# Ordering of ScalarE's sum-of-squares pass (`d_sq`) for the dilated branch's q and k blocks, and its shared junk buffer

A Trainium2 kernel in raw Bass, reviewed for correctness before it was run.

## The reference

~~~python
import math
import jax, jax.numpy as jnp
from jax import lax
import numpy as np
D_MODEL = 1024
BATCH = 1
SEQ = 256
DEPTH = 2
RMS_EPS = 1e-6
ROPE_THETA = 10000.0
ATTN_Q_BLOCK = 128
MLA_HEADS = 4
MLA_NOPE_DIM = 128
MLA_ROPE_DIM = 64
MLA_V_DIM = 128
MLA_QK_DIM = MLA_NOPE_DIM + MLA_ROPE_DIM
MLA_Q_RANK = 384
MLA_KV_RANK = 256
MLA_WIDTH = MLA_HEADS * MLA_V_DIM
DN_HEADS = 4
DN_HEAD_DIM = 128
DN_WIDTH = DN_HEADS * DN_HEAD_DIM
DN_CONV = 4
DN_CHUNK = 64
DIL_WINDOWS = (128, 512, 2048)
DIL_DILATIONS = (1, 4, 16)
DIL_GROUPS = 3
DIL_HEADS_PER_GROUP = 4
DIL_HEAD_DIM = 128
DIL_QKV_WIDTH = DIL_GROUPS * DIL_HEADS_PER_GROUP * DIL_HEAD_DIM
DIL_WIDTH = DIL_HEADS_PER_GROUP * DIL_HEAD_DIM
DIL_BLOCK = 128
N_BRANCHES = 3
BRANCH_WIDTH = 512
IN_SPLITS = (MLA_Q_RANK, MLA_KV_RANK + MLA_ROPE_DIM, MLA_WIDTH,
             3 * DN_WIDTH, DN_HEADS, DN_HEADS, DN_WIDTH,
             3 * DIL_QKV_WIDTH, DIL_WIDTH,
             N_BRANCHES * D_MODEL)
IN_WIDTH = (MLA_Q_RANK + MLA_KV_RANK + MLA_ROPE_DIM + MLA_WIDTH
            + 3 * DN_WIDTH + 2 * DN_HEADS + DN_WIDTH
            + 3 * DIL_QKV_WIDTH + DIL_WIDTH + N_BRANCHES * D_MODEL)
kernel_name = "hybrid_mla_gdn_dilated_gated_merge"
def rms_norm(x, g):
    xf = x.astype(jnp.float32)
    y = xf * lax.rsqrt(jnp.mean(xf * xf, axis=-1, keepdims=True) + RMS_EPS)
    return (y * g.astype(jnp.float32)).astype(x.dtype)
def l2_normalize(x):
    return x * lax.rsqrt(jnp.sum(x * x, axis=-1, keepdims=True) + 1e-6)
def rope_tables(positions, dim):
    inv_freq = 1.0 / (ROPE_THETA ** (jnp.arange(0, dim, 2, dtype=jnp.float32) / dim))
    ang = positions.astype(jnp.float32)[..., None] * inv_freq
    return jnp.cos(ang), jnp.sin(ang)
def apply_rope(x, cos, sin):
    half = x.shape[-1] // 2
    xf = x.astype(jnp.float32)
    x1, x2 = xf[..., :half], xf[..., half:]
    c, s = cos[:, :, None, :], sin[:, :, None, :]
    return jnp.concatenate([x1 * c - x2 * s, x2 * c + x1 * s], axis=-1).astype(x.dtype)
def split_last(t, sizes):
    cuts, acc = [], 0
    for size in sizes[:-1]:
        acc += size
        cuts.append(acc)
    return jnp.split(t, cuts, axis=-1)
def causal_depthwise_conv(x, w):
    k = w.shape[0]
    return lax.conv_general_dilated(
        x, w[:, None, :].astype(x.dtype), window_strides=(1,), padding=[(k - 1, 0)],
        dimension_numbers=('NWC', 'WIO', 'NWC'), feature_group_count=x.shape[-1])
def causal_block_attention(q, k, v, scale):
    B, S, H, dk = q.shape
    dv = v.shape[-1]
    nb = S // ATTN_Q_BLOCK
    q_blocks = jnp.moveaxis(q.reshape(B, nb, ATTN_Q_BLOCK, H, dk), 1, 0)
    k_pos = jnp.arange(S)
    def one_block(args):
        q_blk, blk = args
        s = jnp.einsum('bqhd,bkhd->bhqk', q_blk, k, preferred_element_type=jnp.float32) * scale
        q_pos = blk * ATTN_Q_BLOCK + jnp.arange(ATTN_Q_BLOCK)
        s = jnp.where(k_pos[None, :] <= q_pos[:, None], s, -jnp.inf)
        p = jax.nn.softmax(s, axis=-1)
        return jnp.einsum('bhqk,bkhd->bqhd', p.astype(v.dtype), v)
    o = lax.map(one_block, (q_blocks, jnp.arange(nb)))
    return jnp.moveaxis(o, 0, 1).reshape(B, S, H, dv)
def mla_branch(q_lat, kv_lat, cos, sin, q_a_norm_g, w_q_b, kv_a_norm_g, w_kv_b, q_norm_g, k_norm_g):
    B, S, _ = q_lat.shape
    q = jnp.einsum('bsr,re->bse', rms_norm(q_lat, q_a_norm_g), w_q_b).reshape(B, S, MLA_HEADS, MLA_QK_DIM)
    c_kv, k_pe = kv_lat[..., :MLA_KV_RANK], kv_lat[..., MLA_KV_RANK:]
    kv = jnp.einsum('bsr,re->bse', rms_norm(c_kv, kv_a_norm_g), w_kv_b).reshape(B, S, MLA_HEADS, MLA_NOPE_DIM + MLA_V_DIM)
    k_nope, v = kv[..., :MLA_NOPE_DIM], kv[..., MLA_NOPE_DIM:]
    q_nope = rms_norm(q[..., :MLA_NOPE_DIM], q_norm_g[:MLA_NOPE_DIM])
    q_pe = apply_rope(rms_norm(q[..., MLA_NOPE_DIM:], q_norm_g[MLA_NOPE_DIM:]), cos, sin)
    k_nope = rms_norm(k_nope, k_norm_g[:MLA_NOPE_DIM])
    k_pe = apply_rope(rms_norm(k_pe, k_norm_g[MLA_NOPE_DIM:])[:, :, None, :], cos, sin)
    q_full = jnp.concatenate([q_nope, q_pe], axis=-1)
    k_full = jnp.concatenate([k_nope, jnp.broadcast_to(k_pe, (B, S, MLA_HEADS, MLA_ROPE_DIM))], axis=-1)
    o = causal_block_attention(q_full, k_full, v, MLA_QK_DIM ** -0.5)
    return o.reshape(B, S, MLA_WIDTH)
def chunk_gated_delta_rule(q, k, v, g, beta):
    B, S, H, dk = q.shape
    dv = v.shape[-1]
    C = DN_CHUNK
    N = S // C
    def chunks(t):
        t = jnp.moveaxis(t, 2, 1)
        return t.reshape(B, H, N, C, *t.shape[3:])
    q, k, v, g, beta = (chunks(t) for t in (q, k, v, g, beta))
    gc = jnp.cumsum(g, axis=-1)
    idx = jnp.arange(C)
    incl = idx[:, None] >= idx[None, :]
    strict = idx[:, None] > idx[None, :]
    decay = jnp.exp(jnp.where(incl, gc[..., :, None] - gc[..., None, :], -jnp.inf))
    k_beta = k * beta[..., None]
    lower = jnp.where(strict, jnp.einsum('bhncd,bhnmd->bhncm', k_beta, k) * decay, 0.0)
    rhs = jnp.concatenate([v * beta[..., None], k_beta * jnp.exp(gc)[..., None]], axis=-1)
    sol = lax.linalg.triangular_solve(lower + jnp.eye(C, dtype=lower.dtype), rhs, left_side=True, lower=True)
    u, w = sol[..., :dv], sol[..., dv:]
    qk = jnp.einsum('bhncd,bhnmd->bhncm', q, k) * decay
    def step(state, inp):
        q_i, k_i, u_i, w_i, gc_i, qk_i = inp
        v_new = u_i - jnp.einsum('bhcd,bhde->bhce', w_i, state)
        o_i = (jnp.einsum('bhcd,bhde->bhce', q_i * jnp.exp(gc_i)[..., None], state)
               + jnp.einsum('bhcm,bhme->bhce', qk_i, v_new))
        g_last = gc_i[..., -1:]
        state = (state * jnp.exp(g_last)[..., None]
                 + jnp.einsum('bhcd,bhce->bhde', k_i * jnp.exp(g_last - gc_i)[..., None], v_new))
        return state, o_i
    xs = tuple(jnp.moveaxis(t, 2, 0) for t in (q, k, u, w, gc, qk))
    state0 = jnp.zeros((B, H, dk, dv), jnp.float32)
    _, o = lax.scan(step, state0, xs)
    o = jnp.moveaxis(o, 0, 2).reshape(B, H, S, dv)
    return jnp.moveaxis(o, 1, 2)
def gated_deltanet_branch(qkv, a, b, conv_w, a_log, dt_bias, out_norm_g):
    B, S, _ = qkv.shape
    mixed = jax.nn.silu(causal_depthwise_conv(qkv, conv_w)).astype(jnp.float32)
    q, k, v = jnp.split(mixed, 3, axis=-1)
    q = l2_normalize(q.reshape(B, S, DN_HEADS, DN_HEAD_DIM)) * (DN_HEAD_DIM ** -0.5)
    k = l2_normalize(k.reshape(B, S, DN_HEADS, DN_HEAD_DIM))
    v = v.reshape(B, S, DN_HEADS, DN_HEAD_DIM)
    beta = jax.nn.sigmoid(b.astype(jnp.float32))
    g = -jnp.exp(a_log.astype(jnp.float32)) * jax.nn.softplus(a.astype(jnp.float32) + dt_bias.astype(jnp.float32))
    o = chunk_gated_delta_rule(q, k, v, g, beta)
    return rms_norm(o, out_norm_g).astype(qkv.dtype).reshape(B, S, DN_WIDTH)
def dilated_window_attention(q, k, v, window, dilation):
    B, S, H, hd = q.shape
    reach = window // dilation
    L = S // dilation
    nb = -(-L // DIL_BLOCK)
    Lp = nb * DIL_BLOCK
    def to_blocks(t):
        t = jnp.swapaxes(t.reshape(B, L, dilation, H, hd), 1, 2)
        t = jnp.pad(t, ((0, 0), (0, 0), (0, Lp - L), (0, 0), (0, 0)))
        return t.reshape(B, dilation, nb, DIL_BLOCK, H, hd)
    def with_previous(t):
        prev = jnp.pad(t[:, :, :-1], ((0, 0), (0, 0), (1, 0), (0, 0), (0, 0), (0, 0)))
        return jnp.concatenate([prev, t], axis=3)
    qb = to_blocks(q)
    kb = with_previous(to_blocks(k))
    vb = with_previous(to_blocks(v))
    s = jnp.einsum('bgnqhd,bgnkhd->bgnhqk', qb, kb, preferred_element_type=jnp.float32) * (hd ** -0.5)
    qi = jnp.arange(DIL_BLOCK)[:, None]
    kc = jnp.arange(2 * DIL_BLOCK)[None, :]
    dist = DIL_BLOCK + qi - kc
    band = (dist >= 0) & (dist <= reach)
    has_prev = (jnp.arange(nb) > 0)[:, None, None] | (kc >= DIL_BLOCK)[None]
    valid = band[None] & has_prev
    s = jnp.where(valid[:, None], s, -jnp.inf)
    m = jnp.max(s, axis=-1, keepdims=True)
    e = jnp.exp(s - m)
    den = jnp.sum(e, axis=-1)
    o = jnp.einsum('bgnhqk,bgnkhd->bgnqhd', e, vb.astype(jnp.float32)) / jnp.swapaxes(den, -1, -2)[..., None]
    lse = jnp.swapaxes(m[..., 0] + jnp.log(den), -1, -2)
    def from_blocks(t):
        t = t.reshape(B, dilation, Lp, *t.shape[4:])[:, :, :L]
        return jnp.swapaxes(t, 1, 2).reshape(B, S, *t.shape[3:])
    return from_blocks(o), from_blocks(lse)
def dilated_branch(qkv, cos, sin, q_norm_g, k_norm_g):
    B, S, _ = qkv.shape
    n_heads = DIL_GROUPS * DIL_HEADS_PER_GROUP
    q, k, v = (t.reshape(B, S, n_heads, DIL_HEAD_DIM) for t in jnp.split(qkv, 3, axis=-1))
    q = apply_rope(rms_norm(q, q_norm_g), cos, sin)
    k = apply_rope(rms_norm(k, k_norm_g), cos, sin)
    grp = (B, S, DIL_GROUPS, DIL_HEADS_PER_GROUP, DIL_HEAD_DIM)
    q, k, v = q.reshape(grp), k.reshape(grp), v.reshape(grp)
    outs, lses = [], []
    for gi in range(DIL_GROUPS):
        o_g, lse_g = dilated_window_attention(q[:, :, gi], k[:, :, gi], v[:, :, gi], DIL_WINDOWS[gi], DIL_DILATIONS[gi])
        outs.append(o_g)
        lses.append(lse_g)
    wts = jax.nn.softmax(jnp.stack(lses, axis=0), axis=0)
    o = jnp.sum(wts[..., None] * jnp.stack(outs, axis=0), axis=0)
    return o.reshape(B, S, DIL_WIDTH).astype(qkv.dtype)
def hybrid_layer(x, cos_r, sin_r, cos_h, sin_h, norm_g, w_in, mla_q_a_norm_g, mla_w_q_b,
                 mla_kv_a_norm_g, mla_w_kv_b, mla_q_norm_g, mla_k_norm_g, dn_conv_w, dn_a_log,
                 dn_dt_bias, dn_out_norm_g, dil_q_norm_g, dil_k_norm_g, w_branch, w_out):
    B, S, _ = x.shape
    h = rms_norm(x, norm_g)
    proj = jnp.einsum('bsd,de->bse', h, w_in)
    (q_lat, kv_lat, z_a, dn_qkv, dn_a, dn_b, z_b, dil_qkv, z_c, gate_logits) = split_last(proj, IN_SPLITS)
    y_a = mla_branch(q_lat, kv_lat, cos_r, sin_r, mla_q_a_norm_g, mla_w_q_b, mla_kv_a_norm_g,
                     mla_w_kv_b, mla_q_norm_g, mla_k_norm_g)
    y_b = gated_deltanet_branch(dn_qkv, dn_a, dn_b, dn_conv_w, dn_a_log, dn_dt_bias, dn_out_norm_g)
    y_c = dilated_branch(dil_qkv, cos_h, sin_h, dil_q_norm_g, dil_k_norm_g)
    ys = jnp.stack([y_a * jax.nn.silu(z_a), y_b * jax.nn.silu(z_b), y_c * jax.nn.silu(z_c)], axis=2)
    branch_out = jnp.einsum('bsnc,ncd->bsnd', ys, w_branch)
    gates = jax.nn.sigmoid(gate_logits.reshape(B, S, N_BRANCHES, D_MODEL))
    mixed = jnp.sum(gates * branch_out, axis=2)
    return x + jnp.einsum('bsd,de->bse', mixed, w_out)
def setup_inputs(seed: int = 0) -> dict:
    key = jax.random.key(seed)
    ks = jax.random.split(key, 24)
    f32 = jnp.float32
    def normal(k, shape, fan_in):
        return jax.random.normal(k, shape, f32) * (fan_in ** -0.5)
    def gain(k, shape):
        return 1.0 + 0.02 * jax.random.normal(k, shape, f32)
    x = jax.random.normal(ks[0], (BATCH, SEQ, D_MODEL), f32)
    offsets = jax.random.randint(ks[1], (BATCH, 1), 0, 1024, dtype=jnp.int32)
    positions = jnp.arange(SEQ, dtype=jnp.int32)[None, :] + offsets
    dt = jnp.exp(jax.random.uniform(ks[14], (DEPTH, DN_HEADS), f32, math.log(1e-3), math.log(1e-1)))
    return {
        "x": x,
        "positions": positions,
        "norm_g": gain(ks[2], (DEPTH, D_MODEL)),
        "w_in": normal(ks[3], (DEPTH, D_MODEL, IN_WIDTH), D_MODEL),
        "mla_q_a_norm_g": gain(ks[4], (DEPTH, MLA_Q_RANK)),
        "mla_w_q_b": normal(ks[5], (DEPTH, MLA_Q_RANK, MLA_HEADS * MLA_QK_DIM), MLA_Q_RANK),
        "mla_kv_a_norm_g": gain(ks[6], (DEPTH, MLA_KV_RANK)),
        "mla_w_kv_b": normal(ks[7], (DEPTH, MLA_KV_RANK, MLA_HEADS * (MLA_NOPE_DIM + MLA_V_DIM)), MLA_KV_RANK),
        "mla_q_norm_g": gain(ks[8], (DEPTH, MLA_QK_DIM)),
        "mla_k_norm_g": gain(ks[9], (DEPTH, MLA_QK_DIM)),
        "dn_conv_w": normal(ks[10], (DEPTH, DN_CONV, 3 * DN_WIDTH), DN_CONV),
        "dn_a_log": jnp.log(jax.random.uniform(ks[11], (DEPTH, DN_HEADS), f32, 1.0, 16.0)),
        "dn_dt_bias": dt + jnp.log(-jnp.expm1(-dt)),
        "dn_out_norm_g": gain(ks[12], (DEPTH, DN_HEAD_DIM)),
        "dil_q_norm_g": gain(ks[13], (DEPTH, DIL_HEAD_DIM)),
        "dil_k_norm_g": gain(ks[15], (DEPTH, DIL_HEAD_DIM)),
        "w_branch": normal(ks[16], (DEPTH, N_BRANCHES, BRANCH_WIDTH, D_MODEL), BRANCH_WIDTH),
        "w_out": normal(ks[17], (DEPTH, D_MODEL, D_MODEL), D_MODEL),
    }
def reference(x, positions, norm_g, w_in, mla_q_a_norm_g, mla_w_q_b, mla_kv_a_norm_g, mla_w_kv_b,
              mla_q_norm_g, mla_k_norm_g, dn_conv_w, dn_a_log, dn_dt_bias, dn_out_norm_g,
              dil_q_norm_g, dil_k_norm_g, w_branch, w_out):
    cos_r, sin_r = rope_tables(positions, MLA_ROPE_DIM)
    cos_h, sin_h = rope_tables(positions, DIL_HEAD_DIM)
    for layer in range(DEPTH):
        x = hybrid_layer(x, cos_r, sin_r, cos_h, sin_h, norm_g[layer], w_in[layer],
                         mla_q_a_norm_g[layer], mla_w_q_b[layer], mla_kv_a_norm_g[layer],
                         mla_w_kv_b[layer], mla_q_norm_g[layer], mla_k_norm_g[layer],
                         dn_conv_w[layer], dn_a_log[layer], dn_dt_bias[layer], dn_out_norm_g[layer],
                         dil_q_norm_g[layer], dil_k_norm_g[layer], w_branch[layer], w_out[layer])
    return x
_drawn_inputs = setup_inputs
def setup_inputs(seed=0):
    import zlib
    import numpy as np
    out = dict(_drawn_inputs(seed))
    spreads = {}
    factors = {'norm_g': 3.564,
     'mla_q_a_norm_g': 8.0,
     'mla_kv_a_norm_g': 8.0,
     'mla_q_norm_g': 8.0,
     'mla_k_norm_g': 8.0,
     'dn_out_norm_g': 6.846,
     'dil_q_norm_g': 8.0,
     'dil_k_norm_g': 8.0}
    for name, (base, spread) in spreads.items():
        noise = np.random.default_rng([zlib.crc32(name.encode()), seed]).standard_normal(out[name].shape)
        drawn = base * np.exp(spread * noise) if base else spread * noise
        out[name] = __import__('jax').numpy.asarray(drawn.astype(out[name].dtype))
    for name, factor in factors.items():
        out[name] = (out[name] * factor).astype(out[name].dtype)
    return out
~~~

## The kernel before

This version failed with a data race:

~~~text
RaceCondition: Single-core race (core 0)
WRITE(dn) without proper synchronization with prior op WRITE(dn) which is Activation instruction #168, but this WRITE is only synchronized with Activation instructions through #151.
Prior Instruction I-5646 : ACT Activation wait:S[bank_free0]>=7 out=[dt.float32@dn_set+8704:[[10240, 128], [1, 128]], dt.float32@sm_set+224:[[600, 128], [1, 1]]] in=[dt.float32@at_set+2560:[[10880, 128], [1, 128]], 0, 1, 0] func=ActivationFunctionType.Square 
Current Instruction I-5651 : ACT Activation wait:S[bank_free1]>=8 out=[dt.float32@dn_set+8704:[[10240, 128], [1, 128]], dt.float32@sm_set+236:[[600, 128], [1, 1]]] in=[dt.float32@at_set+3072:[[10880, 128], [1, 128]], 0, 1, 0] func=ActivationFunctionType.Square 
~~~

Parts that the change does not touch are left out, as marked.

~~~python
from contextlib import ExitStack
import numpy as np
import concourse.bass as bass
from concourse import mybir
ALU = mybir.AluOpType
ACT = mybir.ActivationFunctionType
AX = mybir.AxisListType
F32 = mybir.dt.float32
F32R = mybir.dt.float32r
I32 = mybir.dt.int32
P = 128
NT = 2
S = NT * P
D = 1024
KC = D // P
H = 4
HD = 128
W = H * HD
CH = 64
DEPTH = 2
EPS = 1e-6
NEG = -1e30
Q_RANK, KV_RANK, ROPE = 384, 256, 64
QK = HD + ROPE
CONV = 4
GROUPS = 3
DILATIONS = (1, 4, 16)
BRANCHES = 3
SUB = 32
GROUPS_OF = 4
EACH = SUB // GROUPS_OF
SOLVE_FIRST, SOLVE_UNITS = 27, 10
PIECES = 2
WARM = 3
SMALL = 600
TABLES_BEHIND = 4, 14
APART = (1, 2)
ROOTS_BEHIND, SUMS_BEHIND = 20, 34
# ... lines 39 to 43 left out
IN_WIDTH = _at
A, B, C = 0, 1, 2
TWO_PI = 2.0 * np.pi
TWO_PI_PARTS = [6.28125]
TWO_PI_PARTS.append(float((np.float32(TWO_PI - 6.28125).view(np.uint32) & np.uint32(0xFFFFE000)).view(np.float32)))
TWO_PI_PARTS.append(float(np.float32(TWO_PI - sum(TWO_PI_PARTS))))
PI_BELOW = float(np.nextafter(np.float32(np.pi), np.float32(0)))
ROUND = 1.5 * 2.0 ** 23
# ... lines 52 to 67 left out
UNITS = unit_list()
NU = len(UNITS)
PIECES_ALL = DEPTH * NU * PIECES
RAW, SPLIT = 4, 5
ASIDE = 1
# ... lines 73 to 181 left out
ORDER = build_order()
UNIT_BANKS = {
# ... lines 184 to 188 left out
STEP_BANK = {
# ... lines 190 to 234 left out
TURN, TURNS = {}, [0] * 8
# ... lines 236 to 239 left out
RAW_AT, RAW_TOTAL = [], [0] * RAW
# ... lines 241 to 243 left out
COUNT, PLACE = {}, {}
# ... lines 245 to 249 left out
ENDS = sum(ends(_u, PIECES - 1) for _u in range(NU))
GATES = [u[1] for u in UNITS if u[0] == "gate" and u[2] == 0]
# ... lines 252 to 257 left out
TAB_COLS = _at
TAB_FIRST, TAB_SECOND = TAB["tri"][0], TAB["not_tri"][0]
# ... lines 260 to 263 left out
GAIN_COLS = _at
ROWS_CONV, ROWS_NORM = CONV * 3 * H, KC
PRM_NORM, PRM_LAT = 0, ROWS_NORM
PRM_CONV = PRM_LAT + Q_RANK // P + KV_RANK // P
PRM_ROWS = PRM_CONV + ROWS_CONV
# ... lines 269 to 292 left out
def hybrid_trunk(nc, x, positions, norm_g, w_in, mla_q_a_norm_g, mla_w_q_b, mla_kv_a_norm_g, mla_w_kv_b,
                 mla_q_norm_g, mla_k_norm_g, dn_conv_w, dn_a_log, dn_dt_bias, dn_out_norm_g,
                 dil_q_norm_g, dil_k_norm_g, w_branch, w_out, tables, out):
    with ExitStack() as ctx:
        def sb(name, cols, dt=F32, rows=P):
            return ctx.enter_context(nc.sbuf_tensor(name, [rows, cols], dt))
        def sem(name):
            return ctx.enter_context(nc.semaphore(name))
# ... lines 301 to 364 left out
        PT = v3(atb(1024), 2)
# ... lines 366 to 433 left out
        ps = [ctx.enter_context(nc.psum_tensor(f"bank{b}", [P, 512], F32)) for b in range(8)]
# ... lines 435 to 439 left out
        gains_loaded, hi_done, lo_done, piece_done = (sem(k) for k in ("gains_loaded", "hi_done", "lo_done", "piece_done"))
        roots_moved, sums_moved, squares_done = sem("roots_moved"), sem("sums_moved"), sem("squares_done")
        z_tanh = [sem(f"z_tanh{t}") for t in range(NT)]
        own = {e: sem(f"{e}_own") for e in ("vector", "scalar", "gpsimd")}
        seen = dict.fromkeys(own, 0)
        part_done = {}
        OPEN = 1
# ... lines 447 to 471 left out
        def sums_there(layer):
            return sums_moved, (layer + 1) * (3 * NT * NT * 16)
        def squares_there(i, layer, t=1):
            return squares_done, NT * (layer * 2 * GROUPS + 2 * (i // 3) + i % 3) + t + 1
        def block_taken(u, layer, t=1):
            return taken(bank_unit(u, t), layer)
# ... lines 478 to 715 left out
                if j == last_part(a, t):
                    last.then_inc(bank_full[4], 1)
            def dn_gc(step, layer):
                pe.wait_ge(*after("vector", ("dn_g1",), layer))
                pe.wait_ge(start["tab_second"], 16)
                pe.wait_ge(*free(step, layer))
                b = banks(step)[0]
                for i, w in enumerate((const("tri"), const("one").broadcast_to([P, P]))):
                    last = mm(ps[b][:, i * NT * H:(i + 1) * NT * H], w, g_.rearrange("p t h -> p (t h)"), start=True, stop=True)
                last.then_inc(bank_full[b], 1)
            def dn_row(step, layer):
                t = step[1]
                if t == 0:
                    pe.wait_ge(*taken(("dn_gc",), layer))
                four(step, layer, lambda o, h: tr(o, gcs[:, t, h:h + 1].broadcast_to([P, P]), ident))
            def rstd_row(step, layer):
                pe.wait_ge(*after("gpsimd", ("norm",), layer))
                pe.wait_ge(*free(step, layer))
                b = banks(step)[0]
                for t in range(NT):
                    last = tr(ps[b][:, t * P:(t + 1) * P], rstd[:, t:t + 1].broadcast_to([P, P]), ident)
                last.then_inc(bank_full[b], 1)
            def dn_bT(step, layer):
                _, i, t = step
                pe.wait_ge(*after("vector", ("dn_silu", i), layer))
                four(step, layer, lambda o, h: tr(o, feat[i][:, h, t * P:(t + 1) * P], ident))
            def feature_tile(buf, t, h):
                return buf[:, h, t * P:(t + 1) * P]
            def dn_kk(step, layer):
                t = step[1]
                pe.wait_ge(*after("vector", ("dn_silu", 1), layer))
                four(step, layer, lambda o, h: mm(o, feature_tile(kT, t, h), feature_tile(kT, t, h), start=True, stop=True))
            def dn_qk(step, layer):
                t = step[1]
                pe.wait_ge(*after("vector", ("dn_silu", 1), layer))
                four(step, layer, lambda o, h: mm(o, feature_tile(kT, t, h), feature_tile(qT, t, h), start=True, stop=True))
            def across(b, product):
                for n in range(NT * H):
                    for c in range(2):
                        lo, hi = half_rows(c, 0), half_rows(c, 1)
                        last = product(ps[b][:, n * SUB:(n + 1) * SUB], n, lo, hi)
                return last
            def dn_X(step, layer):
                b = banks(step)[0]
                pe.wait_ge(*after("vector", ("dn_T",), layer))
                pe.wait_ge(*free(step, layer))
                across(b, lambda o, n, lo, hi: mm(o[hi, :], U_n[lo, n, hi], d_T[lo, n, :], start=True, stop=True)).then_inc(bank_full[b], 1)
            def dn_TX(step, layer):
                b = banks(step)[0]
                pe.wait_ge(*taken(("dn_X",), layer))
                pe.wait_ge(*free(step, layer))
                across(b, lambda o, n, lo, hi: mm(o[lo, :], X[hi, n, :], d_Tt[hi, n, :], start=True, stop=True))
                hi = half_rows(0, 1)
                for n in range(NT * H):
                    last = mm(ps[b][hi, (NT * H + n) * SUB:(NT * H + n + 1) * SUB], d_Tt[hi, n, :], X[hi, n, :], start=True, stop=True)
                last.then_inc(bank_full[b], 1)
            def halves(step, layer, product):
                b = banks(step)[0]
                pe.wait_ge(*free(step, layer))
                for n in range(NT * H):
                    last = product(ps[b][:, n * CH:(n + 1) * CH], n)
                last.then_inc(bank_full[b], 1)
            def dn_X64(step, layer):
                pe.wait_ge(*taken(("dn_TX",), layer))
                pe.wait_ge(*after("scalar", ("dn_wide",), layer))
                pe.wait_ge(*after("vector", ("dn_wide",), layer))
                halves(step, layer, lambda o, n: mm(o[half_b, :], U_n[half_a, n, half_b], T_a[half_a, n, :], start=True, stop=True))
            def dn_TX64(step, layer):
                pe.wait_ge(*taken(("dn_X64",), layer))
                halves(step, layer, lambda o, n: mm(o[half_a, :], X_b[half_b, n, :], TT_n[half_b, n, half_b], start=True, stop=True))
            def dn_u(step, layer):
                t = step[1]
                wait_taken(step, layer, ("dn_bT", 2, t))
                pe.wait_ge(*taken(("dn_TX64",), layer))
                four(step, layer, lambda o, h: mm(o, d_TT[:, t, h, :], hd(vb, t, h), start=True, stop=True))
            def dn_w(step, layer):
                pe.wait_ge(*taken(("dn_TX64",), layer))
                four(step, layer, lambda o, h: mm(o, hd(kbg, 1, h), d_TT[:, 1, h, :], start=True, stop=True))
            def dn_ds(step, layer):
                pe.wait_ge(*taken(("dn_u", 0), layer))
                four(step, layer, lambda o, h: mm(o, hd(kdec, 0, h), hd(vnew, 0, h), start=True, stop=True))
            def dn_ws(step, layer):
                pe.wait_ge(*taken(("dn_w",), layer))
                pe.wait_ge(*taken(("dn_u", 1), layer))
                pe.wait_ge(*taken(("dn_ds",), layer))
                four(step, layer, lambda o, h: mm(o, wT[:, h * P:(h + 1) * P], state[:, h * P:(h + 1) * P], start=True, stop=True))
            def dn_oc(step, layer):
                t = step[1]
                wait_taken(step, layer, ("dn_qk", t))
                pe.wait_ge(*taken(("dn_ws",) if t else ("dn_u", 0), layer))
                four(step, layer, lambda o, h: mm(o, Aqk[:, t, h, :], hd(vnew, t, h), start=True, stop=True))
            def dn_o(step, layer):
                if step[1] == 0:
                    return
                pe.wait_ge(*taken(("dn_ds",), layer))
                four(step, layer, lambda o, h: mm(o, feature_tile(qT, 1, h), state[:, h * P:(h + 1) * P], start=True, stop=True))
            parts = {"unit": unit, "xT": xT, "mT": mT, "yT": yT_step, "latT": latT, "tr": tr_step, "sc": sc, "pT": pT, "pv": pv,
                     "dn_gc": dn_gc, "dn_row": dn_row, "rstd_row": rstd_row, "dn_bT": dn_bT, "dn_kk": dn_kk,
                     "dn_qk": dn_qk, "dn_X": dn_X, "dn_TX": dn_TX, "dn_X64": dn_X64, "dn_TX64": dn_TX64, "dn_u": dn_u, "dn_w": dn_w, "dn_ds": dn_ds,
                     "dn_ws": dn_ws, "dn_oc": dn_oc, "dn_o": dn_o}
            pe.wait_ge(start["tab_first"], 16)
            def warm_up(n):
                for _ in range(n):
                    mm(ps[1][:, 0:TAB_FIRST], ident, tab[:, 0:TAB_FIRST], start=True, stop=True)
            warm_up(WARM)
            def rows_T(n, b):
                for d in range(DEPTH):
                    last = tr(ps[b][:, d * n:(d + 1) * n], prm_rows[0:n, d * P:(d + 1) * P], ident[0:n, 0:n])
                last.then_inc(start["rows_T"], 1)
            for layer, step in ORDER:
                if (layer, step) == (0, ("xT", 1)):
                    pe.wait_ge(start["first_rows"], 16)
                    rows_T(ROWS_NORM, 2)
                elif (layer, step) == (0, ("unit", 0, 1)):
                    pe.wait_ge(start["rows_loaded"], 3 * 16)
                    rows_T(PRM_ROWS, 3)
                elif (layer, step) == (0, ("unit", unit_of("latq", 0) - 1, 0)):
                    pe.wait_ge(start["rows_copied"], 2)
                if step[0] in parts:
                    parts[step[0]](step, layer)
        @block.scalar
        def _(act):
            av = nc.scalar.activation
            def own_next(ins, layer):
                seen["scalar"] += 1
                ins.then_inc(own["scalar"], 1)
                act.wait_ge(own["scalar"], seen["scalar"])
            def prep(step, layer):
                _, u, p = step
                what, i, hf, nk, n = UNITS[u]
                q = piece_at(layer, u, p)
                if q == ASIDE:
                    return
                k0, k1 = piece(nk, p)
                act.wait_ge(raw_loaded[q % RAW], 16 * RAW_AT[q])
                if q >= SPLIT:
                    act.wait_ge(*used(q - SPLIT))
                av(view(w_hi, q % SPLIT, k1 - k0, n), view(raw, q % RAW, k1 - k0, n), ACT.Copy).then_inc(hi_done, 1)
            def evict(step, layer):
                u = step[1]
                what, i, hf, nk, n = UNITS[u]
                if what in ("out", "dn"):
                    return
                if what == "latkv":
                    act.wait_ge(*after("gpsimd", ("norm",), layer))
                elif what in ("qb", "kvb") and i == 0:
                    act.wait_ge(*after("gpsimd", ("lat_norm",), layer))
                    if what == "kvb":
                        act.wait_ge(*after("scalar", ("q_sq", 1), layer))
                elif what == "dil" and i % 3 < 2:
                    if i == 0:
                        act.wait_ge(*full(("tr", "mkp", 0), layer))
                    else:
                        act.wait_ge(*after("vector", ("d_rope", (i - 1) // 3, 0) if i % 3 == 1 else ("d_rope", i // 3 - 1, 1), layer))
                elif what == "z" and i != A:
                    for j in range(2):
                        act.wait_ge(*full(("yT", {C: A, B: C}[i], j), layer))
                elif what == "gate":
                    if i == GATES[0]:
                        act.wait_ge(*full(("tr", "mqp", 0), layer))
                    else:
                        b = unit_of("branch", GATES[GATES.index(i) - 1])
                        act.wait_ge(*(block_taken(b, layer) if UNITS[b][1] // 2 == A else after("gpsimd", evict_step(b), layer)))
                    if i == GATES[1]:
                        act.wait_ge(*full(("tr", "dk", 2 * GROUPS - 1), layer))
                if by_parity(u):
                    act.wait_ge(*roots_there(layer))
                for t in range(NT):
                    if what == "dil" and i % 3 == 2 and t == 0:
                        if i > 2:
                            act.wait_ge(*full(("pv", i // 3 - 1, 1, 0), layer))
                        else:
                            act.wait_ge(*full(("pv", "m", 1, 0), layer))
                            act.wait_ge(*after("vector", ("m_out",), layer))
                    act.wait_ge(*full(bank_unit(u, t), layer))
                    b = unit_bank(u, t)
                    o = ps[b][:, 0:n]
                    if what == "latq":
                        av(ab[:, t, :], o[:, 0:2 * H], ACT.Copy, scale=rstd[:, t:t + 1])
                        dst, o, func, scale = lat[:, t, 0:Q_RANK], o[:, 2 * H:n], ACT.Copy, rstd[:, t:t + 1]
                    elif what == "latkv":
                        dst, func, scale = lat[:, t, Q_RANK:], ACT.Copy, rstd[:, t:t + 1]
                    elif what == "qb":
                        dst, func, scale = mq[:, t, i * n:(i + 1) * n], ACT.Copy, lrs[:, t, 0:1]
                    elif what == "kvb":
                        dst, func, scale = kv[:, t, i * n:(i + 1) * n], ACT.Copy, lrs[:, t, 1:2]
                    elif what == "dil":
                        dst, func, scale = (stg if i % 3 < 2 else dv)[:, t, :], ACT.Copy, (rstd_par if by_parity(u) else rstd)[:, t:t + 1]
                    elif what == "z":
                        dst, func, scale = z[:, t, :], ACT.Tanh, (hrstd_par if by_parity(u) else hrstd)[:, t:t + 1]
                    elif what == "gate":
                        dst, func, scale = gate[:, t, :], ACT.Tanh, hrstd[:, t:t + 1]
                    av(dst, o, func, scale=scale).then_inc(z_tanh[t] if what == "z" else bank_free[b], 1)
            def d_sq(step, layer):
                _, g, k = step
                i = 3 * g + k
                if g > 0:
                    act.wait_ge(*after("gpsimd", ("d_rs", g - 1, k), layer))
                for t in range(NT):
                    act.wait_ge(*block_taken(unit_of("dil", i), layer, t))
                    for h in range(H):
                        c = slice(h * HD, (h + 1) * HD)
                        ins = av(squares[:, c], stg[:, t, c], ACT.Square, accum_out=d_part[d_slot(i)][:, t, h:h + 1])
                    ins.then_inc(squares_done, 1)
            def q_sq(step, layer):
                i = step[1]
                act.wait_ge(*block_taken(unit_of("qb", i), layer, 0))
                act.wait_ge(*block_taken(unit_of("qb", i), layer))
                for t in range(NT):
                    for h in range(2 * i, 2 * i + 2):
                        for c, n, j in ((h * QK, HD, h), (h * QK + HD, ROPE, H + h)):
                            last = av(kv[:, t, c:c + n], mq[:, t, c:c + n], ACT.Square, scale=float(n ** -0.5), accum_out=hss[:, t, j:j + 1])
                last.then_inc(part("scalar", step), 1)
            def k_sq(step, layer):
                i = step[1]
                act.wait_ge(*block_taken(unit_of("kvb", i), layer, 0))
                act.wait_ge(*block_taken(unit_of("kvb", i), layer))
                for t in range(NT):
                    for h in range(2 * i, 2 * i + 2):
                        last = av(mknT[:, h, t * P:(t + 1) * P], kv[:, t, h * 2 * HD:h * 2 * HD + HD], ACT.Square,
                                  accum_out=hss[:, t, 2 * H + h:2 * H + h + 1])
                last.then_inc(part("scalar", step), 1)
            def norm(step, layer):
                for i in range(2):
                    act.wait_ge(start[f"x_loaded{i}"], 16)
                if layer > 0:
                    act.wait_ge(*out_taken(1, layer - 1))
                for t in range(NT):
                    last = av(mixed[:, t, :], xs[:, t, :], ACT.Square, accum_out=ss_x[:, t:t + 1])
                last.then_inc(part("scalar", step), 1)
            def split_hi(step, layer, k0, dst, scale, n=2):
                act.wait_ge(*full(step, layer))
                for j in range(n):
                    to = dst[0][:, k0 + j]
                    src = ps[banks(step)[0]][:, j * S:(j + 1) * S]
                    last = av(to, src if len(to.shape) == 2 else v3(src, NT), ACT.Copy, scale=scale(k0 + j))
                last.then_inc(part("scalar", step), 1)
            def xT(step, layer):
                if layer > 0:
                    act.wait_ge(*used(piece_at(layer, -2 if step[1] < 2 else -1, 1)))
                else:
                    act.wait_ge(start["rows_copied"], 1)
                split_hi(step, layer, 2 * step[1], hT, lambda c: prm_col(layer, PRM_NORM + c))
            def mT(step, layer):
                split_hi(step, layer, 2 * step[1], hT, lambda c: 0.5)
            def latT(step, layer):
                j = step[1]
                if layer == j == 0:
                    act.wait_ge(start["rows_copied"], 2)
                split_hi(step, layer, 2 * j, yT, lambda c: prm_col(layer, PRM_LAT + c), 2 if j < 2 else 1)
            def yT_step(step, layer):
                _, n, j = step
                act.wait_ge(*used(piece_at(layer, {A: unit_of("kvb", 1), C: unit_of("branch", 2 * A + 1), B: unit_of("branch", 2 * C + 1)}[n], 1)))
                split_hi(step, layer, 2 * j, [rejoined(v) for v in yT] if n == C else yT, lambda c: 1.0)
            def lat_norm(step, layer):
                act.wait_ge(*block_taken(unit_of("latq", 0), layer))
                junk = at[:, 0:NT * 704]
                for t in range(NT):
                    for i, (a, b) in enumerate(((0, Q_RANK), (Q_RANK, Q_RANK + KV_RANK), (Q_RANK + KV_RANK, 704))):
                        last = av(junk[:, t * 704 + a:t * 704 + b], lat[:, t, a:b], ACT.Square, scale=float((b - a) ** -0.5), accum_out=lss[:, t, i:i + 1])
                last.then_inc(part("scalar", step), 1)
            def dn_ea(step, layer):
                act.wait_ge(gains_loaded, (layer + 1) * (7 * 16))
                av(ea, gains("a_log"), ACT.Exp)
            def dn_g0(step, layer):
                act.wait_ge(*after("vector", step, layer))
                av(bt, ab[:, :, H:2 * H], ACT.Tanh, scale=0.5)
                own_next(av(na, na, ACT.Exp), layer)
                av(lnp, na, ACT.Ln, bias=1.0).then_inc(part("scalar", step), 1)
            def dn_gc(step, layer):
                act.wait_ge(*after("vector", step, layer))
                av(egc, gcs[:, :, 0:H], ACT.Exp)
                av(edec, gdiff, ACT.Exp).then_inc(part("scalar", step), 1)
            def rstd_row_copy(step, layer):
                b = banks(step)[0]
                act.wait_ge(*full(step, layer))
                act.copy(row_of_roots, ps[b][:, 0:S]).then_inc(bank_free[b], 1)
            def dn_decay(step, layer):
                act.wait_ge(*after("vector", ("dn_row", 1), layer))
                av(d_Dt, d_Dt, ACT.Exp).then_inc(part("scalar", step), 1)
            def dn_Uc(step, layer):
                for t in range(NT):
                    act.wait_ge(*taken(("dn_kk", t), layer))
                for q in range(P // SUB):
                    r = quarter(q)
                    last = act.copy(d_Uc[r], U_n[r, :, r])
                last.then_inc(part("scalar", step), 1)
            def dn_wide(step, layer):
                act.wait_ge(*after("vector", ("dn_T",), layer))
                for q in range(P // SUB):
                    r = quarter(q)
                    act.copy(TT_n[r, :, r], d_Tt[r])
                for q in range(2):
                    r = quarter(q)
                    last = act.copy(T_a[r, :, r], d_T[r])
                last.then_inc(part("scalar", step), 1)
            def dn_w(step, layer):
                b = banks(step)[0]
                act.wait_ge(*full(step, layer))
                act.copy(wT, ps[b][:, :]).then_inc(bank_free[b], 1)
            def dn_th(step, layer):
                if step[1] > 0:
                    act.wait_ge(*after("scalar", ("dn_ss", step[1] - 1), layer))
                act.wait_ge(*after("vector", ("dn_cv", step[1], 1), layer))
                av(th, conv[step[1]], ACT.Tanh).then_inc(part("scalar", step), 1)
            def dn_ss(step, layer):
                i = step[1]
                for t in range(NT):
                    act.wait_ge(*full(("dn_bT", i, t), layer))
                    b = banks(("dn_bT", i, t))[0]
                    for h in range(H):
                        c = slice(h * HD, (h + 1) * HD)
                        last = av(th[:, t, c], ps[b][:, c], ACT.Square, accum_out=ssd[i][:, t, h:h + 1])
                last.then_inc(part("scalar", step), 1)
            def copies(step, layer):
                k, *a = step
                b = banks(step)[0]
                src = ps[b][:, :]
                t = a[-1] % 2
                tok = slice(t * P, (t + 1) * P)
                act.wait_ge(*full(step, layer))
                if k == "tr":
                    what = a[0]
                    if what == "mkp":
                        for e in range(2):
                            last = av(mkpT[:, e, :], src[:, 0:S], ACT.Copy, scale=const("chunk")[:, e:e + 1])
                        last.then_inc(bank_free[b], 1)
                        return
                    if what == "mqp":
                        act.copy(mqpT.rearrange("p n s -> p (n s)"), src).then_inc(bank_free[b], 1)
                        return
                    else:
                        dst = {"mqn": mqnT, "mkn": mknT, "dq": dqT, "dk": dkT}[what][:, :, tok]
                        src = heads(src)
                        if what in ("dq", "dk") and a[1] // 2 in APART:
                            dst = {"dq": dqT, "dk": dkT}[what].rearrange("p h (e t m) -> p h e t m", e=NT, t=NT)[:, :, :, t, :]
                            src = src.rearrange("p h (m e) -> p h e m", e=NT)
                elif k == "pT":
                    dst = PT[:, PLACE[(layer, step)] % 2, :]
                elif k == "pv":
                    if a[1] != a[2]:
                        return
                    dst = og[a[0]][:, a[1], :]
                else:
                    dst = vnew[:, t, :]
                act.copy(dst, src).then_inc(bank_free[b], 1)
            def pv(step, layer):
                _, a, t, j = step
                if a != "m" and j == last_part(a, t):
                    b = 4
                    if a == 2 and t == 0:
                        act.wait_ge(*sums_there(layer))
                    act.wait_ge(*full(("pv", a, t, 0), layer))
                    act.copy(og[(2, 1, 2)[a]][:, t, :], ps[b][:, :]).then_inc(bank_free[b], 1)
            def soft(step, layer):
                _, a, t = step
                n = 1 + a if a in APART else 0
                act.wait_ge(*after("vector", step, layer))
                for h in range(H):
                    s = Sc[t][:, h, 0:P] if a in APART else Sc[t][:, h, :]
                    scale = 1.0 if a in APART else (hrs if a == "m" else d_root[d_slot(3 * a)])[:, t, h:h + 1]
                    last = av(s, s, ACT.Exp, bias=nmx[:, n, t, h:h + 1], scale=scale, accum_out=den[:, n, t, h:h + 1])
                last.then_inc(part("scalar", step), 1)
            def d_c0(step, layer):
                act.wait_ge(*after("vector", step, layer))
                av(cexp, cexp, ACT.Exp).then_inc(part("scalar", step), 1)
            def d_first(step, layer):
                act.wait_ge(*after("vector", ("d_c1",), layer))
                act.wait_ge(*sums_there(layer))
                for t in range(NT):
                    for h in range(H):
                        o = og[0][:, t, h * HD:(h + 1) * HD]
                        last = av(o, o, ACT.Copy, scale=cexp[:, 0, t, h:h + 1])
                last.then_inc(part("scalar", step), 1)
            parts = {"prep": prep, "d_first": d_first, "evict": evict, "evict_z": evict, "norm": norm, "q_sq": q_sq, "d_sq": d_sq, "k_sq": k_sq, "xT": xT, "mT": mT, "latT": latT, "yT": yT_step, "lat_norm": lat_norm,
                     "dn_ea": dn_ea, "rstd_row": rstd_row_copy, "dn_g0": dn_g0, "dn_gc": dn_gc, "dn_decay": dn_decay, "dn_Uc": dn_Uc, "dn_wide": dn_wide, "dn_w": dn_w, "dn_th": dn_th, "dn_ss": dn_ss, "pv": pv, "soft": soft, "d_c0": d_c0,
                     **dict.fromkeys(("tr", "pT", "dn_u"), copies)}
            act.dma_start(pos_i[:, :], positions.rearrange("b (t p) -> (b p) t", p=P), allow_slow_non_contiguous=True).then_inc(start["pos_loaded"], 16)
            act.dma_start(v3(prm_rows[PRM_NORM:PRM_NORM + ROWS_NORM, :], DEPTH), norm_g.rearrange("l (c p) -> c l p", p=P)).then_inc(start["first_rows"], 16)
            for r0, src in ((PRM_CONV, dn_conv_w.rearrange("l j (f p) -> (j f) l p", p=P)), (PRM_LAT, mla_q_a_norm_g.rearrange("l (c p) -> c l p", p=P)),
                            (PRM_LAT + Q_RANK // P, mla_kv_a_norm_g.rearrange("l (c p) -> c l p", p=P))):
                act.dma_start(v3(prm_rows[r0:r0 + src.shape[0], :], DEPTH), src).then_inc(start["rows_loaded"], 16)
            act.wait_ge(start["tab_first"], 16)
            av(ea[:, 0:1], const("half"), ACT.Sin)
            act.wait_ge(start["rows_T"], 1)
            for d in range(DEPTH):
                last = av(prm_all[:, d * PRM_ROWS:d * PRM_ROWS + ROWS_NORM], ps[2][:, d * ROWS_NORM:(d + 1) * ROWS_NORM], ACT.Copy)
            last.then_inc(start["rows_copied"], 1)
            for layer, step in ORDER:
                if (layer, step) == (0, ("norm",)):
                    act.wait_ge(start["rows_T"], 2)
                    for d in range(DEPTH):
                        a = d * PRM_ROWS
                        av(prm_all[:, a + PRM_LAT:a + PRM_CONV], ps[3][:, a + PRM_LAT:a + PRM_CONV], ACT.Copy)
                        last = av(prm_all[:, a + PRM_CONV:a + PRM_ROWS], ps[3][:, a + PRM_CONV:a + PRM_ROWS], ACT.Copy, scale=0.5)
                    last.then_inc(start["rows_copied"], 1)
                    act.wait_ge(start["angles"], 1)
                    av(angle, angle, ACT.Sin).then_inc(start["sines"], 1)
                if step[0] in parts:
                    parts[step[0]](step, layer)
        @block.vector
        def _(dve):
# ... lines 1118 to 1407 left out
            def d_rope(step, layer):
# ... lines 1409 to 1412 left out
                else:
                    for j in range(2):
                        dve.wait_ge(*full(("tr", "dq", 2 * g + j) if k else ("tr", "dk", 2 * g - 2 + j), layer))
                dve.wait_ge(*squares_there(3 * g + k, layer))
                if g + k == 0:
                    dve.wait_ge(*block_taken(unit_of("branch", GATES[0]), layer))
# ... lines 1419 to 1510 left out
        def _(pool):
# ... lines 1512 to 1624 left out
            def d_rs(step, layer):
                _, g, k = step
                i = 3 * g + k
                pool.wait_ge(*squares_there(i, layer))
                if i == 0:
                    pool.wait_ge(*after("scalar", ("soft", "m", 1), layer))
# ... lines 1631 to 1665 left out
def kernel(**inputs):
# ... lines 1667 to 1674 left out
    args = [nc.dram_tensor(f"in_{name}", a.shape, mybir.dt.from_np(a.dtype), kind="ExternalInput").ap() for name, a in arrays.items()]
    args.append(nc.dram_tensor("out", arrays["x"].shape, F32, kind="ExternalOutput").ap())
# ... lines 1677 to 1680 left out
~~~

## The change

`d_sq` squares each head of the dilated branch's q and k tokens on ScalarE and keeps only the row sums from `accum_out`; the elementwise squares go to a 512-column scratch called `squares`. Both token tiles, both of q and k, all groups and both layers use that one scratch. The change makes each pass over the scratch wait until the previous pass has completed, using the `squares_done` semaphore that each pass already increments. The very first pass has no predecessor and skips the wait.

~~~diff
--- before.py
+++ after.py
@@ -912,8 +912,10 @@
                 if g > 0:
                     act.wait_ge(*after("gpsimd", ("d_rs", g - 1, k), layer))
                 for t in range(NT):
                     act.wait_ge(*block_taken(unit_of("dil", i), layer, t))
+                    if layer + i + t > 0:
+                        act.wait_ge(squares_done, squares_there(i, layer, t)[1] - 1)
                     for h in range(H):
                         c = slice(h * HD, (h + 1) * HD)
                         ins = av(squares[:, c], stg[:, t, c], ACT.Square, accum_out=d_part[d_slot(i)][:, t, h:h + 1])
                     ins.then_inc(squares_done, 1)
~~~

## The check

The check is the build for the chip, then a run in the instruction-level simulator with its race detector on. The run must end, and the outputs must be finite and agree with the reference within bounds. The ways it can end:

A. it passes
B. a data race: two accesses to the same memory (SBUF, PSUM or DRAM) that nothing orders, a PSUM bank conflict among them
C. a semaphore race: a wait that different increments can meet, or an increment or clear that is not ordered with a wait and can change what the wait sees
D. deadlock or hang: instructions wait on each other for ever, whether the build finds the cycle, the simulator stops, or the run times out
E. NaN or inf turns up in an output or on the way
F. wrong values: finite, but they differ from the reference by more than the check allows
G. a read of memory that was never written or still holds another tile's data, or an access out of bounds
H. the build refuses the kernel: no space, an operand or instruction that the hardware rules do not allow, or a check of the builder such as low-precision accumulation
I. the chip stops the program with an error

## The review, before the run

**The reported race.** The two instructions write `dn_set+8704` and differ in input (`at_set+2560` against `+3072`, 512 columns apart) and in accumulator (`+224` against `+236`). They are head 0 of t=0 and head 0 of t=1 in one `d_sq` step. The only wait before the second was `block_taken(unit_of("dil", i), layer, t)`. It proves that an eviction has finished, not the t=0 squares (#168).

**The new wait, in numbers.** `squares_there(i, layer, t)` gives `NT * (layer * 6 + 2 * (i // 3) + i % 3) + t + 1`.
- Layer 0, i=0: t=0 skips the wait and t=1 waits for 1.
- i=1: waits for 2 and 3. i=3: waits for 4 and 5. i=4: 6 and 7. i=6: 8 and 9. i=7: 10 and 11.
- Layer 1, i=0, t=0: `layer + i + t` is 1, and the wait is for 12. Layer 0 makes 3 groups × 2 × 2 tiles = 12 increments.
- Each pass therefore waits for exactly the number of passes before it.

**Coverage.** `ins.then_inc(squares_done, 1)` sits on head 3, the last activation of the pass. ScalarE is a strict FIFO and the detector counts "through" an instruction number, so heads 0 to 2 are covered as well. Inside one pass the four heads write disjoint columns `c` and need no order.

**Deadlock and semaphore race.** The wait targets increments made earlier on the same engine, so it can block only if the steps run out of (g, k) order. The evictions need ascending blocks: i%3==1 waits for `("d_rope", (i - 1) // 3, 0)`, and the next group's i%3==0 waits for `("d_rope", i // 3 - 1, 1)`. VectorE and GpSimd already use the same cumulative formula. In the code shown, only ScalarE increments `squares_done`, so no other increment can meet the wait.

**`stg`.** The read after eviction is ordered by `block_taken`. Overwriting by the next block is ordered because the eviction waits for `d_rope`, and `d_rope` waits for `squares_there(3 * g + k, layer)` with default t=1, which covers both tiles.

**`d_part`.** GpSimd's `d_rs` waits for `squares_there(i, layer)` before reading. For g > 0, `d_sq` waits for `("d_rs", g - 1, k)` before writing. This assumes that `d_slot` keeps q and k apart, which is not shown. Across layers, the `norm` result from GpSimd is awaited by ScalarE's `latkv` eviction, which orders the old reads before the new writes.

**`squares` against the rest of `dn_set`: the least trusted place.** Columns 8704 to 9215 belong to the DeltaNet region, and its layout is left out. Another buffer may share them.
- Later DeltaNet writers mostly depend on VectorE (`dn_th` waits for `dn_cv`; `dn_w` follows the solve).
- VectorE has waited for `squares_done` in every `d_rope`, so those writes are transitively ordered if DeltaNet follows the dilated blocks in `ORDER`.
- `SOLVE_FIRST, SOLVE_UNITS = 27, 10` points to a late solve.
- An overlap with a buffer zeroed once at the start, or with one live during the dilated branch, would give a race or wrong values. The shown code cannot exclude this.
- The t=0 pass of the first block raised no complaint against earlier accesses to its columns.

**Numerics.** The arithmetic is untouched. `Square` with `accum_out` over 128 columns follows the same form as `q_sq` and `k_sq`. Nothing reads the elementwise squares in the code shown. There is no new PSUM access, shape or dtype.

**Remaining risk.** The earlier run stopped in the first `d_sq` step, so later steps and layer 1 are not confirmed by that run. The chains that could be traced close.

Chances: A 0.68, B 0.16, C 0.01, D 0.04, E 0.02, F 0.06, G 0.02, H 0.01, I 0.00.

Forecast: A

## The result

The version passed the check.

## Why

The earlier run and the diff decide this. The version before stopped on a race between two writes to `dn_set+8704`. The version after differs only by the new wait, and it passed.

**What was missing.** Every `d_sq` pass writes `squares[:, c]`, and both token tiles use the same 512 columns. The message names two ScalarE writes whose inputs start at `at_set+2560` and `at_set+3072`, one 512-column tile apart, so they are head 0 of t=0 and head 0 of t=1. The later one carries `wait:S[bank_free1]>=8`, which comes from `block_taken`. That wait proves only an eviction; the message has the write synchronized "through #151", while the earlier squares are #168. Program order on ScalarE does not satisfy the detector for two such writes.

**Why the new wait closes it.** `act.wait_ge(squares_done, squares_there(i, layer, t)[1] - 1)` asks for the number of passes before this one. In layer 0 that is none and 1 for i=0, 2 and 3 for i=1, 4 and 5 for i=3, 6 and 7 for i=4, 8 and 9 for i=6, and 10 and 11 for i=7. Layer 1 starts at 12, the total of layer 0. The increment sits on head 3, the last activation of a pass. Reaching it vouches for heads 0 to 2 as well, because the detector counts "through" an instruction.

**Which waits do the work.** Reading the code, consecutive blocks within a layer already had an order. The eviction of block i waits for `d_rope` of the block before, and `d_rope` waits for `squares_there(3 * g + k, layer)`, which covers both tiles. The gap was between t=0 and t=1 of one block, where neither eviction depends on the first pass. Many of the 23 new waits may therefore be redundant; leaving any out was not run.

**Why it does not hang.** Each value is met by increments issued earlier on the same engine, provided that the blocks come in ascending order. The eviction waits need that order too, and the run ended.

**Slips that would break it (not run).**
- Without the `- 1`, layer 0's t=0 pass of i=0 is still skipped by the guard, but its t=1 pass would wait for 2, and the second increment is that pass's own: a hang.
- With the default t, i=1 at t=0 would wait for 3 when only 2 have been counted: a hang.
- With the wait moved above the `t` loop, the reported pair would stay unordered.
- The guard `layer + i + t > 0` skips only a wait for 0, so it does not decide correctness.

**What else could have failed.** `squares` lies in `dn_set`, whose layout is left out. In the passing run the detector reported no unordered access to those columns in either layer. It does not say which line orders each neighbour. `d_part` is read by `d_rs` after `squares_there(i, layer)` and, for g > 0, rewritten after `("d_rs", g - 1, k)`; the values agreed with the reference.

## On a chip

No run above was on a chip, so timing is open; ScalarE evaluates table fits with a per-function error budget (the Trainium skill, "ScalarE: Activation LUTs"). Nothing shown measures whether two back-to-back ScalarE writes to one scratch could really land out of order, and nothing in the code shown reads the elementwise squares, so whether the earlier race could have had an effect there is open.

## The review in hindsight

The review forecast A and was right. The deciding step was "The new wait, in numbers": it evaluated `squares_there` for every block of layer 0, saw that each pass waits for exactly the passes before it, and checked the layer boundary at 12. Placing the increment on head 3 and tying it to the detector's "through" wording closed the question of heads 0 to 2.

Its largest doubt, an overlap of `squares` with other buffers in `dn_set`, rested on lines left out, and 0.16 on B was a fair price.

One thing it could have drawn from its own material is missing. It noted that the eviction waits for `d_rope` and that `d_rope` waits for both tiles of `squares_there`, but joined the two only for `stg`. The same chain orders `squares` between consecutive blocks of a layer. That leaves t=0 against t=1 as the gap, the pair in the message; the new wait orders the other passes either way.

## What to carry to other kernels

A junk output that nothing reads is still a write. When several ScalarE instructions write the same bytes of it, the race detector wants a completion wait or an explicit drain between them, and program order is not enough. When adding such a wait on a cumulative semaphore, tabulate the value for every trip and across the outer loop: for one scratch reused on every trip, check that it equals the increments issued before that trip and leaves out the trip's own, and that the increment sits on the last instruction of each pass, on an engine that runs its queue in order.
